# A change to a kernel

A Trainium2 kernel in raw Bass. Each change is traced through the code before it is run; then its result is given, and at the end why.

## The inputs

From the reference program:

~~~python
D_MODEL = 1024
BATCH = 1
SEQ = 1024
DEPTH = 1
MEM_LEN = 256
RWKV_HEAD_DIM = 64
RWKV_WIDTH = D_MODEL // 2
RWKV_HEADS = RWKV_WIDTH // RWKV_HEAD_DIM
DECAY_LORA = 64
ICLR_LORA = 64
GATE_LORA = 160
RWKV_IN = 3 * RWKV_WIDTH + DECAY_LORA + ICLR_LORA + GATE_LORA
RWKV_GN_EPS = 64e-5
DIFF_HEAD_DIM = 64
DIFF_WIDTH = D_MODEL - RWKV_WIDTH
DIFF_HEADS = DIFF_WIDTH // (2 * DIFF_HEAD_DIM)
DIFF_IN = 3 * DIFF_WIDTH
MIX_IN = RWKV_IN + DIFF_IN
Q_BLOCK = 128
CROSS_HEADS = 4
CROSS_HEAD_DIM = D_MODEL // CROSS_HEADS
N_EXPERTS = 32
TOP_K = 4
D_FF_EXPERT = D_MODEL
SWIGLU_LIMIT = 7.0
SWIGLU_ALPHA = 1.702
MOE_BLOCK = 128
NORM_EPS = 1e-5
kernel_name = 'hymba_rwkv7_diffattn_moe_layer'
_drawn_inputs = setup_inputs
def setup_inputs(seed: int = 0) -> dict:
    key = jax.random.key(seed)
    ks = iter(jax.random.split(key, 48))
    f32 = jnp.float32
    L, D, E, F = DEPTH, D_MODEL, N_EXPERTS, D_FF_EXPERT
    C, d = RWKV_WIDTH, DIFF_HEAD_DIM
    def normal(shape, scale):
        return scale * jax.random.normal(next(ks), shape, f32)
    def gain(shape):
        return 1.0 + 0.02 * jax.random.normal(next(ks), shape, f32)
    def uniform(shape, lo, hi):
        return jax.random.uniform(next(ks), shape, f32, lo, hi)
    return {
        'x': normal((BATCH, SEQ, D), 1.0),
        'mem': normal((BATCH, MEM_LEN, D), 1.0),
        'norm_mix_g': gain((L, D)),
        'w_in': normal((L, D, MIX_IN), D ** -0.5),
        'shift_mu': uniform((L, RWKV_IN), 0.0, 1.0),
        'w0': uniform((L, C), -4.0, 1.0),
        'w_decay_up': normal((L, DECAY_LORA, C), 0.5 * DECAY_LORA ** -0.5),
        'a0': normal((L, C), 0.1),
        'w_iclr_up': normal((L, ICLR_LORA, C), ICLR_LORA ** -0.5),
        'w_gate_up': normal((L, GATE_LORA, C), GATE_LORA ** -0.5),
        'k_k': 0.85 + normal((L, C), 0.02),
        'k_a': gain((L, C)),
        'r_k': normal((L, RWKV_HEADS, RWKV_HEAD_DIM), 0.1),
        'lnx_g': gain((L, C)),
        'lnx_b': normal((L, C), 0.01),
        'lambda_q1': normal((L, d), 0.1),
        'lambda_k1': normal((L, d), 0.1),
        'lambda_q2': normal((L, d), 0.1),
        'lambda_k2': normal((L, d), 0.1),
        'subln_g': gain((L, 2 * d)),
        'w_out': normal((L, D, D), D ** -0.5),
        'norm_cross_g': gain((L, D)),
        'norm_mem_g': gain((L, D)),
        'w_cq': normal((L, D, D), D ** -0.5),
        'w_ckv': normal((L, D, 2 * D), D ** -0.5),
        'w_co': normal((L, D, D), D ** -0.5),
        'norm_ffn_g': gain((L, D)),
        'w_router': normal((L, D, E), D ** -0.5),
        'b_router': normal((L, E), 0.01),
        'w1': normal((L, E, D, 2 * F), D ** -0.5),
        'b1': normal((L, E, 2 * F), 0.01),
        'w2': normal((L, E, F, D), F ** -0.5),
        'b2': normal((L, E, D), 0.01),
        'norm_final_g': gain((D,)),
    }
def setup_inputs(seed=0):
    import zlib
    import numpy as np
    out = dict(_drawn_inputs(seed))
    spreads = {}
    factors = {'k_k': 3.499,
     'lnx_b': 6.765,
     'norm_cross_g': 6.26,
     'norm_mem_g': 4.999,
     'b1': 44.927,
     'b2': 51.434,
     'norm_final_g': 8.076,
     'norm_ffn_g': 5.462,
     'b_router': 8.0}
    for name, (base, spread) in spreads.items():
        noise = np.random.default_rng([zlib.crc32(name.encode()), seed]).standard_normal(out[name].shape)
        drawn = base * np.exp(spread * noise) if base else spread * noise
        out[name] = __import__('jax').numpy.asarray(drawn.astype(out[name].dtype))
    for name, factor in factors.items():
        out[name] = (out[name] * factor).astype(out[name].dtype)
    return out
~~~

## The kernel

This version passes the check below. Parts that the changes do not touch are left out, as marked.

~~~python
from contextlib import ExitStack
import numpy as np
import concourse.bass as bass
from concourse import mybir
F32 = mybir.dt.float32
BF16 = mybir.dt.bfloat16
F32R = mybir.dt.float32r
I32 = mybir.dt.int32
U32 = mybir.dt.uint32
ALU = mybir.AluOpType
ACT = mybir.ActivationFunctionType
AX = mybir.AxisListType.X
P = 128
EPS = 1e-5
ds = bass.ds
class Steps:
    def __init__(self, sem, names, back=1):
        self.sem, self.names, self.start = sem, names, max(1, back * len(names))
# ... lines 19 to 21 left out
    def value(self, name, i=0):
        return i * len(self.names) + self.start + self.names.index(name) + 1
    def step(self, name):
        self.at %= len(self.names)
        assert self.names[self.at] == name, (self.names[self.at], name)
        self.at += 1
        return self.sem, 1
# ... lines 29 to 36 left out
    def sb(self, name, shape, dt=F32, side=None):
        return self.ctx.enter_context(self.nc.sbuf_tensor(f"{self.name}_{name}", shape, dt, side=side))
# ... lines 39 to 43 left out
        made = self.nc.alloc_semaphore(f"{self.name}_{name}")
        self.ctx.callback(Scope.spent.append, made)
        return made
    def steps(self, name, names, back=1):
        return Steps(self.sem(name), names, back)
# ... lines 49 to 61 left out
    made = S.steps("pool_made", ["zero", "ident"])
# ... lines 63 to 74 left out
def project_channels(nc, name, w, high, low, results, raw, w_in, factors=None, mu=None, also=(), behind=()):
    T = 1024
    per = len(results)
    with ExitStack() as ctx:
        S = scope(nc, ctx, name)
        w_high = S.sb("w_high", [P, 2, 8, P], F32R)
        w_low = S.sb("w_low", [P, 2, 8, P], F32R)
        product = S.ps("product", [P, 2, T])
        tiles = [f"tile{c}" for c in range(per)]
# ... lines 84 to 180 left out
    for name, source, n in wanted:
# ... lines 182 to 195 left out
    D, TT = 1024, 8
# ... lines 197 to 202 left out
        S = scope(nc, ctx, "front")
# ... lines 204 to 207 left out
        stage = S.sb("stage", [P, 2, 512])
# ... lines 209 to 217 left out
        product = S.ps("product", [P, 2, 512])
# ... lines 219 to 224 left out
        pe_steps = S.steps("pe", ["mem0", "mem1"] + [n for m in range(8) for n in [f"kv{m}"] + [f"turn{t}" for t in turns_after.get(m, [])]] +
                           [f"value{t}" for t in range(TT)])
# ... lines 227 to 230 left out
        dve_steps = S.steps("dve", ["mem_mean", "mem_rstd", "mem_rows0", "mem_rows1", "mean", "rstd", "rows0", "rows1"] +
                            [n for t in range(TT) for n in ([f"split{t - 6}"] if t >= 6 else []) + [f"low{t}"] + ([f"rows{t + 2}"] if t + 2 < TT else [])] +
                            ["q_scale", "k_scale", "cross_scale", "product0", "product1", "sums", "difference", "lambda"])
# ... lines 234 to 397 left out
def mixing(nc, I, u, across, high, low, qk_raw, qk_in, raw, both, bias, masks, C):
    H, T, B = 4, 1024, 8
# ... lines 400 to 421 left out
    square = blocks
    with ExitStack() as ctx:
        S = scope(nc, ctx, "mixing")
# ... lines 425 to 437 left out
        product = S.ps("product", [P, 2, 512])
# ... lines 439 to 457 left out
        raised = S.steps("raised", ["exp0", "exp1"], back=2)
# ... lines 459 to 486 left out
        with nc.Block() as block:
# ... lines 488 to 505 left out
            def _(pool):
                pool.sem_inc(ready.sem, ready.start)
                pool.sem_inc(masked.sem, masked.start)
                def follows():
                    pool.wait_ge(masked.sem, masked.so_far())
# ... lines 511 to 517 left out
                pool.wait_ge(taken.sem, taken.value("square", N - 1))
# ... lines 519 to 542 left out
                pool.affine_select(out=own[:], in_=own[:], compare_op=ALU.is_ge, fill=0.0, base=15,
                                   pattern=[[16, 8]], channel_multiplier=-1).then_inc(*masked.step("own2"))
                for l in range(4, 7):
# ... lines 546 to 550 left out
                    pool.affine_select(out=second, in_=second, compare_op=ALU.is_ge, fill=0.0, base=0,
                                       pattern=[[-2 * m, n], [0, m]], channel_multiplier=1).then_inc(*masked.step(f"l{l}_low"))
                    follows()
                    pool.affine_select(out=second, in_=second, compare_op=ALU.is_ge, fill=0.0, base=m - 1,
                                       pattern=[[2 * m, n], [0, m]], channel_multiplier=-1).then_inc(*masked.step(f"l{l}_high"))
# ... lines 556 to 896 left out
                    dve.wait_ge(taken.sem, taken.value("square", 8 * h + 7))
# ... lines 898 to 955 left out
                dve.tensor_scalar(root, root, 1e-12, None, ALU.max).then_inc(*dve_keys.step("floor"))
# ... lines 957 to 968 left out
def rwkv_keys(nc, u, a, kkn, root, spread, grow, C, attended, kept_rows):
    with ExitStack() as ctx:
        S = scope(nc, ctx, "keys")
# ... lines 972 to 977 left out
        raised = S.steps("raised", ["key0", "key1", "key2"])
# ... lines 979 to 1022 left out
def rwkv_chunks(nc, u, kka, kkn, fall, room, more_room, last_room, masks, gate, C, next_w, next_raw, next_in, behind, next_lhs, next_parts,
                kept_rows):
    corr_mask, level_mask, blocks, own = masks
    NCH, H, CT, M = 8, 8, 4, 64
    SIDE, GROUPS = 16, 8
# ... lines 1028 to 1034 left out
    with ExitStack() as ctx:
        S = scope(nc, ctx, "chunk")
# ... lines 1037 to 1039 left out
        corr_place, room = room
# ... lines 1041 to 1064 left out
        X = S.ps("made", [P, 4, 512])
        R = S.ps("solving", [P, 2, 512])
        Y = S.ps("output", [P, 2, 512])
        pe_steps = S.steps("products", names(("rhs0", 0), ("b", 3), ("solve0", 0), ("k", 2), ("state0", 0), ("turn", 1), ("rhs1", 0), ("turn_b", 1), ("solve1", 0),
                                             ("bonus", 3), ("state1", 0), ("p4", 1), ("keyed", 1), ("y", 0), ("q4", 1), ("read", 1), ("p5", 1),
                                             ("begun", 1), ("q5", 1), ("rows", -1),
                                             last=(("rhs0", 0), ("solve0", 0), ("state0", 0), ("rhs1", 0), ("solve1", 0), ("rows", -1), ("y", 0)),
                                             final=(("rows", -1),)), back=0)
# ... lines 1073 to 1078 left out
        dve_steps = S.steps("vector", names(("mask_b0", 3), ("mask_b1", 3), ("with_bonus", -2), ("gate", -2), ("add0", 0), ("state0", 0),
                                            ("mask_k0", 2), ("mask_k1", 2), ("part4", 1), ("part5", 1), ("inv", 1), ("invT", 1), ("sum", -1), ("mean", -1), ("subtract", -1),
                                            ("add1", 0), ("state1", 0), ("squares", -1), ("variance", -1), ("bonus", 3), ("centre", 4), ("rstd", -1), ("rows", -1),
                                            ("s4", 1), ("t4", 1), ("ab", 4), ("b", 4), ("a", 4), ("t5", 1), ("r", 4), ("k", 4),
                                            last=tuple((name, -1) for name in ("sum", "mean", "subtract", "squares", "variance")) +
                                            (("with_bonus", -2), ("gate", -2), ("add0", 0), ("state0", 0), ("rstd", -1), ("rows", -1)),
# ... lines 1085 to 1110 left out
        with nc.Block() as block:
# ... lines 1112 to 1148 left out
            def _(pool):
# ... lines 1150 to 1163 left out
                pool.affine_select(out=eye16[:], in_=eye16[:], compare_op=ALU.is_equal, fill=0.0, base=0,
                                   pattern=[[1, SIDE], [-1, SIDE]], channel_multiplier=0).then_inc(identity, 1)
                pool.wait_ge(identity, 2)
                pool.wait_ge(fitted.sem, fitted.end())
                def solve_blocks(n):
# ... lines 1169 to 1173 left out
                    for j in range(1, SIDE - 1):
                        rest = SIDE - 1 - j
                        product = outer[:, 0:rest * j].rearrange("p (i c) -> p i c", c=j)
# ... lines 1177 to 1199 left out
            def _(act):
# ... lines 1201 to 1226 left out
                def product(n, l):
# ... lines 1228 to 1242 left out
                def square(n):
# ... lines 1244 to 1303 left out
            def _(dve):
                dve.sem_inc(dve_steps.sem, dve_steps.start)
                dve.sem_inc(edges.sem, edges.start)
                def follows():
                    dve.wait_ge(dve_steps.sem, dve_steps.so_far())
# ... lines 1309 to 1372 left out
                def raised(n):
# ... lines 1374 to 1663 left out
def project_and_norm(nc, name, lhs, w, x, gain, C, load, high, low, raw, w_in, next_w, next_raw, next_in, begin_parts):
    D, T, COLS, TT = 1024, 1024, 256, 8
    PARTS = D // COLS
    LAST = PARTS - 1
    with ExitStack() as ctx:
        S = scope(nc, ctx, name)
        first = begin_parts(S)
# ... lines 1671 to 1677 left out
        product = S.ps("product", [P, 4, 512])
# ... lines 1679 to 1685 left out
        pe_steps = S.steps("pe", cells + [n for s in steps_of for n in ([cell(LAST, s)] if s < TT else []) +
                                          ([f"turn{s - 2}"] if 0 <= s - 2 < TT else [])])
# ... lines 1688 to 1690 left out
        dve_steps = S.steps("dve", [f"low{t}" for t in range(1, TT)] + ["w1"] +
                            [n for c in range(LAST) for n in [cell(c, t) for t in range(TT)] + ([f"w{c + 2}"] if c + 2 < PARTS else [])] +
                            [n for s in steps_of for n in ([cell(LAST, s)] if s < TT else []) +
                             ([f"mean{s - 1}"] if 0 <= s - 1 < TT else []) +
                             ([f"rest{s - 3}"] if 0 <= s - 3 < TT else []) +
                             ([f"rstd{s - 1}", f"rows{s - 1}"] if 0 <= s - 1 < TT else [])])
# ... lines 1697 to 1830 left out
def cross_attention(nc, qT, kT, v, arrived, oT, C, next_w, next_raw, next_in):
    H, M = 4, 256
    with ExitStack() as ctx:
        S = scope(nc, ctx, "cross")
# ... lines 1835 to 1845 left out
        raised = S.steps("raised", [f"exp{h}" for h in range(H)], back=2)
# ... lines 1847 to 1937 left out
NE, TOPK, T_ALL = 32, 4, 1024
WINDOW = 176
LEAST = 128
ENDS = (1, 2, 3, 9, 14, 18)
WIDTHS = (WINDOW, 168, 160, 144, 140, 132, LEAST)
FINAL = len(ENDS)
NEW = ENDS[-1]
WINDOWS = NE + TOPK * T_ALL // LEAST
SLOTS = 32 * 6
PITCH = T_ALL + 80
LISTED = -(-(NE * PITCH + SLOTS) // P) * P
ROWS = T_ALL + LISTED // P
# ... lines 1950 to 1961 left out
def project_norm_route(nc, I, across, x, h_rows, sum_rows, floors, listed, filled, pieces, loaded, high, low, raw, w_in, R, C):
    D, T, COLS, TT = 1024, 1024, 256, 8
# ... lines 1964 to 1968 left out
    with ExitStack() as ctx:
        S = scope(nc, ctx, "w_co")
# ... lines 1971 to 1973 left out
        chosen = S.sb("chosen", [P, TT, TOPK, NE])
# ... lines 1975 to 1977 left out
        larger = junk.rearrange("p (e f) -> p e f", f=NE)
        b1_rows = rows[0:NE].rearrange("p j n -> p (j n)")
        b2_rows = chosen[0:NE].rearrange("p t j e -> p (t j e)")
        sums, mean, root, rstd, total, lead = (S.sb(n, [P, TT]) for n in ("sums", "mean", "root", "rstd", "total", "lead"))
        weights = S.sb("weights", [P, 8, NE])
        base, number = (S.sb(n, [P, NE]) for n in ("base", "number"))
        room = S.sb("room", [P, NE])
        order_of, cap = S.sb("order_of", [P, NE]), S.sb("cap", [P, NE])
        earlier, ones = S.sb("earlier", [P, P]), S.sb("ones", [P, P])
        unused = S.sb("unused", [P, LISTED // P, 2], I32)
        logits, member = S.sb("logits", [P, TT, NE]), S.sb("member", [P, TT, NE])
        before = S.sb("before", [P, TT + 1, NE])
        best, index = S.sb("best", [P, TT, 8]), S.sb("index", [P, TT, 8], U32)
        index_f, dest = S.sb("index_f", [P, TT, TOPK]), S.sb("dest", [P, TT, TOPK])
        spot_at = S.sb("spot_at", [P, TT, TOPK], I32)
        place, spot = S.sb("place", [P, TT, NE]), S.sb("spot", [P, 2, TOPK, NE])
        counts, key, reverse = S.sb("counts", [P, NE]), S.sb("key", [P, NE]), S.sb("reverse", [P, NE])
        wider, less = spot[:].rearrange("p j k e -> p (j k) e")[:, 0:FINAL], S.sb("less", [P, NE])
        over, over_i = S.sb("over", [P, NE]), S.sb("over_i", [P, NE], I32)
        first = S.sb("first", [P, NE + 1])
        window, reach = (S.sb(n, [P, 1]) for n in ("window", "reach"))
# ... lines 1999 to 2004 stand in the diff
        counted = S.ps("counted", [P, 512])
        rank = counted[:, 0:2 * NE].rearrange("p (j e) -> p j e", e=NE)
# ... lines 2007 to 2016 stand in the diff
        order = [(c, t) for c in range(PAIRED) for t in range(TT)]
        for s in range(TT + 1):
            order += [(PAIRED, s)] if s < TT else []
            order += [(LAST, s - 1)] if s >= 1 else []
        def at(s, back, *names):
            return [f"{n}{s - back}" for n in names] if 0 <= s - back < TT else []
# ... lines 2023 to 2029 stand in the diff
                            [n for c in range(PAIRED) for n in [cell(c, t) for t in range(TT)] + [f"w{c + 2}"] +
                             (["bias_up", "bias_down", "linear", "none"] if c == 0 else [])] +
# ... lines 2032 to 2040 stand in the diff
                def part(c):
                    if c >= 2:
                        sp.wait_ge(dve_steps.sem, dve_steps.value(f"w{c - 2}"))
                    load_column_part(sp, w, raw, w_in, c, COLS)
# ... lines 2045 to 2048 left out
                sp.dma_start(base[:], row_to_all(I["b_router"][0])).then_inc(base_in, 16)
                sp.wait_ge(made.sem, made.value("place"))
                sp.dma_start(listed.rearrange("(p n) a -> p (n a)", p=P), unused[:].rearrange("p n a -> p (n a)")).then_inc(cleared, 16)
                part(2)
                part(3)
                sp.wait_ge(dve_steps.sem, dve_steps.value(f"w{LAST}"))
                sp.dma_start(gains, row_to_all(I["norm_ffn_g"][0])).then_inc(gain_in, 16)
# ... lines 2056 to 2064 stand in the diff
                    sp.dma_start(pieces[:, c].rearrange("p k n -> p (k n)").rearrange("p (k n) -> p k n", n=1024),
                                 I["w1"][0][ds(e, 1), c * 512:(c + 1) * 512, 0:1024].rearrange("a (k p) n -> p (a k) n", p=P)).then_inc(loaded[c], 16)
                sp.wait_ge(dve_steps.sem, dve_steps.value("floor_rows"))
                sp.dma_start(floors.rearrange("(t p) a -> t (p a)", p=P), R.floor_rows[:]).then_inc(R.floored, 16)
                for j in range(2):
                    sp.wait_ge(rows_out[j], 16 * (TT // 2))
            @block.scalar
            def _(act):
# ... lines 2073 to 2085 left out
                for s in steps_of:
# ... lines 2087 to 2090 left out
                    if 0 <= s - 1 < TT:
                        t = s - 1
                        act.wait_ge(dve_steps.sem, dve_steps.value(cell(LAST, t)))
                        if t >= 1:
                            act.wait_ge(act_steps.sem, act_steps.value(f"sum{t - 1}"))
                        act.activation(junk, x[:, t * D:(t + 1) * D], ACT.Square,
                                       accum_out=sums[:, t:t + 1]).then_inc(*act_steps.step(f"sum{t}"))
# ... lines 2098 to 2112 left out
                act.wait_ge(dve_steps.sem, dve_steps.value("sum"))
# ... lines 2114 to 2118 left out
                        act.wait_ge(dve_steps.sem, dve_steps.value("rank"))
# ... lines 2120 to 2124 left out
            def _(dve):
# ... lines 2126 to 2142 left out
                def follows():
                    dve.wait_ge(dve_steps.sem, dve_steps.so_far())
# ... lines 2145 to 2205 left out
                for s in steps_of:
# ... lines 2207 to 2212 left out
                    if s == 4:
                        dve.wait_ge(made.sem, made.end())
# ... lines 2215 to 2218 left out
                dve.memset(first[:], float(NE)).then_inc(*dve_steps.step("zero"))
                dve.wait_ge(raised, 1)
                dve.tensor_reduce(R.total[:], R.gate[:].rearrange("p (t j) -> p t j", j=TOPK), AX, ALU.add).then_inc(*dve_steps.step("sum"))
                follows()
                dve.tensor_tensor(R.floor[:], R.total[:], R.total[:], ALU.mult).then_inc(*dve_steps.step("square"))
                follows()
                dve.tensor_scalar(R.floor[:], R.floor[:], EPS, None, ALU.mult).then_inc(*dve_steps.step("floor"))
                dve.wait_ge(pe_steps.sem, pe_steps.value("count"))
                dve.scalar_tensor_tensor(key[:], count, float(NE), reverse[:], ALU.mult, ALU.add).then_inc(*dve_steps.step("key"))
                dve.tensor_copy(counts[:], count).then_inc(*dve_steps.step("count"))
                follows()
                dve.tensor_tensor(larger[:], key[:].unsqueeze(1).to_broadcast([P, NE, NE]),
                                  key[:].unsqueeze(2).to_broadcast([P, NE, NE]), ALU.is_gt).then_inc(*dve_steps.step("larger"))
                follows()
                dve.tensor_reduce(order_of[:], larger[:], AX, ALU.add).then_inc(*dve_steps.step("rank"))
# ... lines 2234 to 2243 stand in the diff
                dve.tensor_scalar(over_i[:], over[:], 0.0, None, ALU.max).then_inc(*dve_steps.step("over_int"))
                follows()
                dve.tensor_copy(over[:], over_i[:]).then_inc(*dve_steps.step("over_float"))
                follows()
                dve.tensor_tensor_scan(first[:, 1:NE + 1], ones[:, 0:NE], over[:], float(NE), ALU.mult, ALU.add).then_inc(*dve_steps.step("scan"))
                follows()
                dve.tensor_copy(R.windows[:], first[:, NE:NE + 1]).then_inc(*dve_steps.step("first"))
                dve.tensor_scalar(own[:], order_of[:], window[:, 0:1], None, ALU.is_equal).then_inc(*dve_steps.step("own"))
                dve.tensor_scalar(begun[:], first[:], window[:, 0:1], None, ALU.is_le).then_inc(*dve_steps.step("begun"))
                dve.scalar_tensor_tensor(origin[:], first[:, 0:NE], -float(LEAST), cap[:], ALU.mult, ALU.add).then_inc(*dve_steps.step("origin"))
                follows()
                dve.tensor_tensor(spilled[:], begun[:, 0:NE], begun[:, 1:NE + 1], ALU.subtract).then_inc(*dve_steps.step("spilled"))
# ... lines 2256 to 2258 left out
                dve.tensor_tensor(moved[:, 0, :], hot[:], number[:], ALU.mult).then_inc(*dve_steps.step("owner_of"))
                dve.scalar_tensor_tensor(moved[:, 1, :], origin[:], reach[:, 0:1], spilled[:], ALU.add, ALU.mult).then_inc(*dve_steps.step("source_of"))
                follows()
                dve.tensor_reduce(column[:, 0:2], moved[:], AX, ALU.add).then_inc(*dve_steps.step("columns"))
                follows()
                dve.scalar_tensor_tensor(column[:, 1:2], column[:, 0:1], float(PITCH), column[:, 1:2], ALU.mult, ALU.add).then_inc(*dve_steps.step("source"))
# ... lines 2265 to 2274 stand in the diff
                pe.sem_inc(pe_steps.sem, pe_steps.start)
                def products(c, t):
                    now = slice(t * P, (t + 1) * P)
                    n = order.index((c, t))
# ... lines 2279 to 2284 left out
                    to = product[:, n % 2, 0:COLS]
# ... lines 2286 to 2290 left out
                for c in range(PAIRED):
                    for t in range(TT):
                        products(c, t)
                    if c == 0:
                        pe.wait_ge(b_in, 32)
                        for n in range(24):
                            if n < 16:
                                source = b1_rows[:, (n // 2) * 256:(n // 2 + 1) * 256].rearrange("e (p two) -> e two p", two=2)[:, n % 2, :]
                            else:
                                source = b2_rows[:, (n - 16) * P:(n - 15) * P]
                            ins = pe.transpose(flipped[:, 0, n * NE:(n + 1) * NE], source, C.ident[0:NE, 0:NE])
                        ins.then_inc(*pe_steps.step("biases"))
                for s in steps_of:
# ... lines 2304 to 2325 left out
                    if 0 <= s - 5 < TT:
                        t = s - 5
                        if t == 0:
                            pe.wait_ge(made.sem, made.end())
                        pe.wait_ge(dve_steps.sem, dve_steps.value(f"before{t}"))
                        if t >= 1:
                            pe.wait_ge(dve_steps.sem, dve_steps.value(f"place{t - 1}"))
                        pe.matmul(rank[:, t % 2, :], earlier[:], member[:, t, :], start=True, stop=False)
                        pe.matmul(rank[:, t % 2, :], ones[:], before[:, t, :], start=False, stop=True).then_inc(*pe_steps.step(f"rank{t}"))
                pe.wait_ge(dve_steps.sem, dve_steps.value(f"place{TT - 1}"))
                pe.matmul(count, ones[:], before[:, TT, :], start=True, stop=True).then_inc(*pe_steps.step("count"))
                pe.wait_ge(dve_steps.sem, dve_steps.value("count"))
                pe.transpose(floor_turned, R.floor[:], C.ident[:]).then_inc(*pe_steps.step("floors"))
# ... lines 2339 to 2344 stand in the diff
                pool.memset(R.index[:], 0).then_inc(R.numbered, 1)
                pool.wait_ge(R.numbered, 1)
                for q in range(4):
                    pool.memset(R.quarter[32 * q:32 * q + 32, :], q).then_inc(R.numbered, 1)
                pool.wait_ge(R.numbered, 5)
                pool.memset(unused[:], 0).then_inc(*made.step("unused"))
                pool.iota(number[:], pattern=[[1, NE]], base=0, channel_multiplier=0,
                          allow_small_or_imprecise_dtypes=True).then_inc(*made.step("number"))
                pool.iota(room[:], pattern=[[PITCH, NE]], base=0, channel_multiplier=0,
                          allow_small_or_imprecise_dtypes=True).then_inc(*made.step("room"))
                pool.iota(reverse[:], pattern=[[-1, NE]], base=NE - 1, channel_multiplier=0,
                          allow_small_or_imprecise_dtypes=True).then_inc(*made.step("reverse"))
                pool.iota(R.pair[:, :, :, 0], pattern=[[4 * P, TT], [0, TOPK]], base=0, channel_multiplier=4).then_inc(*made.step("token"))
                pool.wait_ge(made.sem, made.value("unused"))
                pool.iota(unused[:, :, 0], pattern=[[4, LISTED // P]], base=4 * T_ALL, channel_multiplier=0).then_inc(*made.step("place"))
                pool.memset(ones[:], 1.0).then_inc(*made.step("ones"))
                pool.memset(earlier[:], 1.0).then_inc(*made.step("earlier"))
                pool.wait_ge(made.sem, made.so_far())
                pool.affine_select(out=earlier[:], in_=earlier[:], compare_op=ALU.is_ge, fill=0.0,
                                   base=-1, pattern=[[1, P]], channel_multiplier=-1).then_inc(*made.step("triangle"))
                pool.iota(window[:], pattern=[[0, 1]], base=-1, channel_multiplier=1,
# ... lines 2366 to 2371 stand in the diff
                    if 0 <= s - 5 < TT:
                        t = s - 5
                        pool.wait_ge(dve_steps.sem, dve_steps.value(f"at{t}"))
# ... lines 2375 to 2389 stand in the diff
                    pool.wait_ge(rows_out[j], 16 * (TT // 2))
# ... lines 2391 to 2396 stand in the diff
    N, GROUPS = WINDOW, SLOTS // 32
    RING = 6
    with ExitStack() as ctx:
        S = scope(nc, ctx, "experts")
        pairs, index, quarter, x, y, more = R.pairs, R.index, R.quarter, R.x, R.y, R.more
        pair_lead = pairs.bitcast(F32)
        going = S.sb("going", [P, 2, GROUPS], I32)
        xs = S.sb("xs", [P, 8, SLOTS])
# ... lines 2405 to 2410 left out
        yT = S.sb("yT", [P, 8, SLOTS])
# ... lines 2412 to 2415 left out
        tiles = [spare[:, t, :] for t in range(4)] + [more[:, t, :] for t in range(3)] + [piece3[:, 0]]
        junk = piece3[:, 1]
        fetched, before, totals, ended = (piece2[:, n] for n in range(4))
# ... lines 2419 to 2438 left out
        index_in, x_in, numbered, started, floored = R.index_in, R.x_in, R.numbered, R.started, R.floored
# ... lines 2440 to 2442 left out
        pe_steps = S.steps("multiplied", [f"up{u}" for u in range(UNITS)] + [f"down{n}" for n in range(8)], back=2)
# ... lines 2444 to 2453 left out
        dve_split = S.steps("split_low", ["hidden0", "hidden1", "w0", "w1", "hidden2", "w2", "w3", "w4", "w5", "hidden3", "w6", "w7", "token"], back=2)
        weighed, row_pair_in, row_bias_in, rows_added, last_added = (S.sem(n) for n in ("weighed", "row_pair_in", "row_bias_in", "rows_added", "last_added"))
        quarters = h_rows.rearrange("t (q n) -> (t q) n", q=4)
        sums = sum_rows.rearrange("t (q n) -> (t q) n", q=4)
        def number_of_windows(eng):
            return eng.value_load(R.windows[0:1, 0:1], min_val=NE, max_val=WINDOWS)
        def owner_of(eng, r):
            return eng.value_load(R.owner[0:1, ds(r + 1, 1)], min_val=0, max_val=NE - 1)
        def source_of(eng, r):
            return eng.value_load(R.source[0:1, ds(r + 1, 1)], min_val=0, max_val=LISTED - SLOTS)
        with nc.Block() as block:
            @block.sync
            def _(sp):
                def owner(r):
                    return sp.value_load(R.owner[0:1, ds(r + 1, 1)], min_val=0, max_val=NE - 1)
                def load_up(e, c, r):
                    sp.wait_ge(act_flat.sem, act_flat.value(f"flat{c // 2 * 4 + 3}", r - 1))
                    sp.dma_start(raw[c], I["w1"][0][ds(e, 1), c % 2 * 512:(c % 2 + 1) * 512, c // 2 * 1024:(c // 2 + 1) * 1024].rearrange("a (k p) n -> p (a k) n", p=P)).then_inc(loaded[c], 16)
                def load_down(e, c, r):
                    sp.wait_ge(pe_steps.sem, pe_steps.value("down7", r - 1))
                    sp.dma_start(raw[4 + c], I["w2"][0][ds(e, 1), c * 512:(c + 1) * 512, :].rearrange("a (k p) n -> p (a k) n", p=P)).then_inc(loaded[4 + c], 16)
                first = owner(0)
                load_up(first, 2, 0)
# ... lines 2477 to 2487 stand in the diff
                    load_up(following, 2, r + 1)
                    load_up(following, 3, r + 1)
                    beyond = owner(r + 2)
                    load_up(beyond, 0, r + 2)
                    load_up(beyond, 1, r + 2)
                    following = owner(r + 1)
                    load_down(following, 0, r + 1)
                    load_down(following, 1, r + 1)
                    return following
                def load_row_bias(e):
                    sp.dma_start(row_bias[:], I["b2"][0][ds(e, 1), :].partition_broadcast(P).rearrange("p a n -> p (a n)")).then_inc(row_bias_in, 16)
# ... lines 2499 to 2509 left out
                load_down(following, 0, last - 1)
                load_down(following, 1, last - 1)
                sp.wait_ge(added, 16 * COLUMN_GROUPS)
                sp.wait_ge(dve_split.sem, dve_split.value("token", last - 2))
                sp.wait_ge(last_added, 16)
                for t in range(TT):
                    if t == 7:
                        sp.wait_ge(act_flat.sem, act_flat.value("flat7", last - 1))
                    sp.dma_start(tiles[t], sum_rows[t * P:(t + 1) * P, :]).then_inc(summed[t], 16)
# ... lines 2519 to 2523 left out
            def _(pool):
                def gather(r, k):
                    size = 32 * GROUPS_OF[k]
                    row = source_of(pool, r)
                    for q in range(4):
                        pool.dma_start(pairs[32 * q:32 * q + 32, 0:GROUPS_OF[k], :], listed[ds(row, size), :].rearrange("(g j) a -> j g a", j=32),
                                       allow_slow_non_contiguous=True).then_inc(index_in, 16)
                    pool.wait_ge(index_in, r * 64 + 64)
                    pool.tensor_tensor(index[:, 0:GROUPS_OF[k]], pairs[:, 0:GROUPS_OF[k], 0], quarter[:, 0:GROUPS_OF[k]], ALU.add).then_inc(numbered, 1)
                    if isinstance(r, int) and r <= NEW:
                        pool.wait_ge(numbered, 4 * r + 7)
                    else:
                        pool.wait_ge(numbered, r + 3 * NEW + 7)
                    pool.wait_ge(dve_x.sem, dve_x.value("x", r - 1))
                    pool.sem_inc(held, 1)
# ... lines 2539 to 2544 stand in the diff
                    pool.sem_inc(held, 1)
                    pool.tensor_copy(going[:, 1, :], going[:, 0, :]).then_inc(numbered, 1)
                    pool.tensor_copy(leads[:], pair_lead[:, :, 1]).then_inc(numbered, 1)
                    pool.wait_ge(numbered, 4 * r + 9)
                    pool.sem_inc(held, 1)
                    pool.tensor_copy(going[:, 0, :], index[:]).then_inc(numbered, 1)
                    pool.wait_ge(numbered, 4 * r + 10)
# ... lines 2552 to 2557 left out
                def fetch_row_pairs(r):
                    if not isinstance(r, int):
                        pool.wait_ge(act_hidden.sem, act_hidden.value("exp", r - 1))
                        pool.wait_ge(dve_split.sem, dve_split.value("token", r - 1))
                    row = source_of(pool, r)
                    pool.dma_start(row_pair[:], listed[ds(row, P), :]).then_inc(row_pair_in, 16)
                def add_whole_rows(r, signal):
                    pool.wait_ge(weighed, r + 3)
                    pool.wait_ge(dve_split.sem, dve_split.value("token", r))
                    pool.sem_inc(held, 1)
                    pool.indirect_dma_start(sum_rows, bass.IndirectOffsetOnAxis(ap=row_token[:, 0:1], axis=0),
                                            y_row, None, compute_op=ALU.add).then_inc(signal, 16)
                pool.memset(going[:], 0).then_inc(numbered, 1)
                pool.wait_ge(numbered, 7)
# ... lines 2572 to 2577 stand in the diff
                    elif begin < NEW:
                        if begin > 1:
                            pool.wait_ge(added, 16 * groups_before(begin - 1, back))
                        keep_places(begin)
                        gather(begin + 1, following)
# ... lines 2583 to 2595 left out
                row = source_of(pool, last - 1)
                pool.dma_start(last_pair[:], listed[ds(row, P), :]).then_inc(last_in, 16)
                add_whole_rows(last - 2, last_added)
                pool.wait_ge(floored, 16)
                pool.wait_ge(dve_last.sem, dve_last.value("row"))
                pool.indirect_dma_start(last_stat[:, 0:1], None, floors,
# ... lines 2602 to 2606 left out
                pool.indirect_dma_start(fetched, None, sum_rows,
# ... lines 2608 to 2614 left out
            def _(act):
# ... lines 2616 to 2625 left out
                def square(t):
# ... lines 2627 to 2676 left out
                def window(r, w):
# ... lines 2678 to 2764 left out
            def _(dve):
# ... lines 2766 to 2815 left out
                    dve.tensor_scalar(row_token[:], row_pair[:, 0:1], 0.25, None, ALU.mult).then_inc(*dve_split.step("token"))
# ... lines 2817 to 2837 left out
                    dve.tensor_scalar(last_token[:, 0:1], last_pair[:, 0:1], 0.25, None, ALU.mult).then_inc(*dve_last.step("token"))
                    dve.wait_ge(dve_last.sem, dve_last.so_far())
                    dve.tensor_scalar(last_token[:, 1:2], last_token[:, 0:1], float(T_ALL - 1), None, ALU.min).then_inc(*dve_last.step("row"))
# ... lines 2841 to 2871 left out
                def window(r, back, k, following, first, last=False):
# ... lines 2873 to 2946 left out
            def _(pe):
# ... lines 2948 to 2982 left out
                def window(r, w, last=False):
# ... lines 2984 to 3028 left out
def build(nc, I, out, stop=99):
    C = Constants()
    Scope.spent = []
    with ExitStack() as top:
# ... lines 3033 to 3038 left out
        sum_rows = nc.dram_tensor("sum_rows", [ROWS, 1024], F32).ap()
        floors = nc.dram_tensor("floors", [T_ALL, 1], F32).ap()
# ... lines 3041 to 3050 left out
        with ExitStack() as mix:
# ... lines 3052 to 3065 left out
            with ExitStack() as c:
# ... lines 3067 to 3070 left out
                room = scope(nc, c, "r").sb("room", [P, 10240])
# ... lines 3072 to 3086 left out
        with ExitStack() as c:
            H = scope(nc, c, "hc")
# ... lines 3089 to 3109 left out
        R = Constants()
        R.pair = G.sb("pair", [P, 8, TOPK, 2], I32)
        R.weight = R.pair.bitcast(F32)
# ... lines 3113 to 3118 left out
        listed = nc.dram_tensor("listed", [LISTED, 2], I32).ap()
# ... lines 3120 to 3124 left out
        with ExitStack() as c:
            H = scope(nc, c, "w_co")
# ... lines 3127 to 3165 left out
~~~

## The check

Each version is built for the chip and then run in the instruction-level simulator with its race detector on. The run must end, and the outputs must be finite and agree with the reference within bounds. A version can fail by a data race, a semaphore race, a deadlock, NaN or inf, wrong values, a read of memory that it has not written, or a refusal by the build. The simulator fills memory that was never written with NaN and refuses most reads of bytes that still belong to an earlier tile.

## Change 1, to the kernel above

~~~diff
--- before.py
+++ after.py
@@ -1999,6 +1999,14 @@
         own, begun, hot, spilled = S.sb("own", [P, NE]), S.sb("begun", [P, NE + 1]), S.sb("hot", [P, NE]), S.sb("spilled", [P, NE])
         origin, moved = S.sb("origin", [P, NE]), S.sb("moved", [P, 2, NE])
         column, diagonal = S.sb("column", [P, 2]), S.sb("diagonal", [P, 2, TABLE])
+        token_of, border, corner = S.sb("token_of", [P, TT]), S.sb("border", [P, 5]), S.sb("corner", [P, 1])
+        free = place[:].rearrange("p t e -> p (t e)")
+        offset, below = free[:, 0:32], free[:, 32:64]
+        past = free[:, 64:104].rearrange("p (t n) -> p t n", n=5)
+        group, within, lowest = free[:, 104:112], free[:, 112:120], free[:, 120:128]
+        in_group = free[:, 128:176].rearrange("p (t g) -> p t g", g=6)
+        list_of, list_at = free[:, 184:216], free[:, 176:177]
+        within_all = free[:, 216:248]
         product = S.ps("product", [P, 2, 512])
         flipped = S.ps("flipped", [P, 2, D])
         logit = S.ps("logit", [P, 2, NE])
@@ -2007,10 +2015,11 @@
         count = counted[:, 2 * NE:3 * NE]
         table = counted[:, P:P + 2 * TABLE].rearrange("p (j w) -> p j w", w=TABLE)
         floor_turned = counted[0:TT, 512 - P:512]
+        first_tokens = counted[:, 272:278]
         b_in, router_in, base_in, gain_in = (S.sem(n) for n in ("b_in", "router_in", "base_in", "gain_in"))
         cleared, regrouped, scattered, raised = (S.sem(n) for n in ("cleared", "regrouped", "scattered", "raised"))
         rows_out = [S.sem(f"rows_out{j}") for j in range(2)]
-        made = S.steps("made", ["unused", "number", "room", "reverse", "token", "place", "ones", "earlier", "triangle", "window", "reach"])
+        made = S.steps("made", ["unused", "number", "room", "reverse", "token", "place", "ones", "earlier", "triangle", "window", "reach", "token_of", "border"] + [f"corner{q}" for q in range(4)])
         steps_of = range(TT + 5)
         def cell(c, t):
             return f"c{c}_{t}"
@@ -2023,7 +2032,7 @@
         pe_steps = S.steps("pe", [n for c in range(PAIRED) for n in [cell(c, t) for t in range(TT)] + (["biases"] if c == 0 else [])] +
                            [n for s in steps_of for n in at(s, 0, f"c{PAIRED}_") + at(s, 1, f"c{LAST}_") +
                             at(s, 3, "turn") + at(s, 4, "logits") + at(s, 5, "rank")] +
-                           ["count", "floors", "table"])
+                           ["count", "floors", "table", "first_tokens"])
         act_steps = S.steps("act", ["high0", "w0"] + [f"high{t}" for t in range(1, TT)] + [f"w{c}" for c in range(1, PARTS)] +
                             [n for s in steps_of for n in at(s, 2, "root") + at(s, 1, "sum") + at(s, 3, "out")])
         dve_steps = S.steps("dve", ["low0", "w0"] + [f"low{t}" for t in range(1, TT)] + ["w1"] +
@@ -2032,9 +2041,10 @@
                             [n for s in steps_of for n in at(s, 0, f"c{PAIRED}_") + at(s, 1, f"c{LAST}_") + at(s, 2, "mean", "rstd", "rows") +
                              at(s, 4, "logits", "best", "index", "float", "lead", "chosen", "member", "before") +
                              at(s, 5, "place", "spot", "dest", "at")] +
-                            ["zero", "sum", "square", "floor", "key", "count", "larger", "rank"] + [f"wider{n}" for n in range(FINAL)] + ["cap", "less", "over", "over_int",
+                            ["zero", "sum", "square", "floor", "key", "count", "larger", "rank"] + [f"wider{n}" for n in range(FINAL)] + ["list_of", "cap", "list_at", "less", "offset", "over", "over_int",
                              "over_float", "scan", "first", "own", "begun", "origin", "spilled", "hot", "owner_of", "source_of", "columns",
-                             "source", "diagonal0", "diagonal1", "owner_int", "source_int", "floor_rows"])
+                             "source", "diagonal0", "diagonal1", "below", "raised", "lowest", "past", "group", "within",
+                             "owner_int", "source_int", "in_group", "within_all", "tokens_in", "in_place0", "in_place1", "floor_rows"])
         with nc.Block() as block:
             @block.sync
             def _(sp):
@@ -2056,9 +2066,6 @@
                 for t in range(TT):
                     sp.wait_ge(regrouped, t + 1)
                     sp.dma_start(h_rows[t * P:(t + 1) * P, :], quarters[:, t % 2, :]).then_inc(rows_out[t % 2], 16)
-                for t in range(TT):
-                    sp.wait_ge(R.staged, t + 1)
-                    sp.dma_start(sum_rows[t * P:(t + 1) * P, :], R.stage[t]).then_inc(R.started, 16)
                 sp.wait_ge(dve_steps.sem, dve_steps.value("owner_int"))
                 e = sp.value_load(R.owner[0:1, ds(1, 1)], min_val=0, max_val=NE - 1)
                 for c in range(2):
@@ -2234,10 +2241,13 @@
                 follows()
                 for n in range(FINAL):
                     dve.tensor_scalar(wider[:, n, :], order_of[:], float(ENDS[n]), float(WIDTHS[n] - WIDTHS[n + 1]), ALU.is_lt, ALU.mult).then_inc(*dve_steps.step(f"wider{n}"))
+                dve.scalar_tensor_tensor(list_of, order_of[:], 0.0, room[:], ALU.is_equal, ALU.mult).then_inc(*dve_steps.step("list_of"))
                 follows()
                 dve.tensor_reduce(cap[:], wider.rearrange("p n e -> p e n"), AX, ALU.add).then_inc(*dve_steps.step("cap"))
+                dve.tensor_reduce(list_at, list_of, AX, ALU.add).then_inc(*dve_steps.step("list_at"))
                 follows()
                 dve.tensor_scalar(less[:], cap[:], -1.0 / LEAST, (LEAST - 1) / (2 * LEAST) - 1.0, ALU.mult, ALU.add).then_inc(*dve_steps.step("less"))
+                dve.tensor_scalar(offset, dest[:].rearrange("p t j -> p (t j)"), list_at, None, ALU.subtract).then_inc(*dve_steps.step("offset"))
                 follows()
                 dve.scalar_tensor_tensor(over[:], counts[:], 1.0 / LEAST, less[:], ALU.mult, ALU.add).then_inc(*dve_steps.step("over"))
                 follows()
@@ -2265,10 +2275,37 @@
                 follows()
                 for n in range(2):
                     dve.tensor_scalar(diagonal[:, n, :], C.ident[:, 0:TABLE], column[:, n:n + 1], None, ALU.mult).then_inc(*dve_steps.step(f"diagonal{n}"))
+                dve.tensor_scalar(below, offset, 0.0, 4.0 * PITCH * NE, ALU.is_lt, ALU.mult).then_inc(*dve_steps.step("below"))
+                follows()
+                dve.tensor_tensor(offset, offset, below, ALU.add).then_inc(*dve_steps.step("raised"))
+                follows()
+                dve.tensor_reduce(lowest, offset.rearrange("p (t j) -> p t j", j=TOPK), AX, ALU.min).then_inc(*dve_steps.step("lowest"))
+                follows()
+                dve.tensor_tensor(past, lowest.unsqueeze(2).to_broadcast([P, TT, 5]), border[:].unsqueeze(1).to_broadcast([P, TT, 5]),
+                                  ALU.is_ge).then_inc(*dve_steps.step("past"))
+                follows()
+                dve.tensor_reduce(group, past, AX, ALU.add).then_inc(*dve_steps.step("group"))
+                follows()
+                dve.scalar_tensor_tensor(within, group, -32.0, lowest, ALU.mult, ALU.add).then_inc(*dve_steps.step("within"))
                 dve.wait_ge(pe_steps.sem, pe_steps.value("table"))
                 dve.tensor_copy(R.owner[:], table[:, 0, :]).then_inc(*dve_steps.step("owner_int"))
                 dve.tensor_copy(R.source[:], table[:, 1, :]).then_inc(*dve_steps.step("source_int"))
+                follows()
+                dve.tensor_tensor(in_group, number[:, 0:6].unsqueeze(1).to_broadcast([P, TT, 6]), group.unsqueeze(2).to_broadcast([P, TT, 6]),
+                                  ALU.is_equal).then_inc(*dve_steps.step("in_group"))
+                dve.tensor_copy(within_all.rearrange("p (t q) -> p t q", q=4), within.unsqueeze(2).to_broadcast([P, TT, 4])).then_inc(*dve_steps.step("within_all"))
+                follows()
+                dve.tensor_tensor(in_group, in_group, token_of[:].unsqueeze(2).to_broadcast([P, TT, 6]), ALU.mult).then_inc(*dve_steps.step("tokens_in"))
+                for h in range(2):
+                    tiles = slice(4 * h, 4 * h + 4)
+                    dve.tensor_tensor(chosen[:, tiles].rearrange("p t q j -> p (t q) j"), number[:].unsqueeze(1).to_broadcast([P, 16, NE]),
+                                      within_all[:, 16 * h:16 * h + 16].unsqueeze(2).to_broadcast([P, 16, NE]),
+                                      ALU.is_equal).then_inc(*dve_steps.step(f"in_place{h}"))
                 dve.tensor_copy(R.floor_rows[:], floor_turned).then_inc(*dve_steps.step("floor_rows"))
+                dve.wait_ge(pe_steps.sem, pe_steps.value("first_tokens"))
+                dve.wait_ge(R.numbered, 5)
+                dve.tensor_scalar(R.index[:], first_tokens, corner[:, 0:1], None, ALU.add).then_inc(R.numbered, 1)
+                dve.wait_ge(R.numbered, 6)
                 dve.wait_ge(dve_steps.sem, dve_steps.end())
             @block.tensor
             def _(pe):
@@ -2339,6 +2376,11 @@
                 pe.wait_ge(dve_steps.sem, dve_steps.value("diagonal1"))
                 pe.matmul(table.rearrange("p j w -> p (j w)"), ones[:], diagonal[:].rearrange("p j w -> p (j w)"),
                           start=True, stop=True).then_inc(*pe_steps.step("table"))
+                for t in range(TT):
+                    if t % 4 == 0:
+                        pe.wait_ge(dve_steps.sem, dve_steps.value(f"in_place{t // 4}"))
+                    ins = pe.matmul(first_tokens, chosen[:, t].rearrange("p q j -> p (q j)"), in_group[:, t, :], start=(t == 0), stop=(t == TT - 1))
+                ins.then_inc(*pe_steps.step("first_tokens"))
             @block.gpsimd
             def _(pool):
                 pool.sem_inc(made.sem, made.start)
@@ -2366,6 +2408,13 @@
                           allow_small_or_imprecise_dtypes=True).then_inc(*made.step("window"))
                 pool.iota(reach[:], pattern=[[0, 1]], base=0, channel_multiplier=LEAST,
                           allow_small_or_imprecise_dtypes=True).then_inc(*made.step("reach"))
+                pool.iota(token_of[:], pattern=[[4 * P, TT]], base=-4 * T_ALL, channel_multiplier=4,
+                          allow_small_or_imprecise_dtypes=True).then_inc(*made.step("token_of"))
+                pool.iota(border[:], pattern=[[32, 5]], base=32, channel_multiplier=0,
+                          allow_small_or_imprecise_dtypes=True).then_inc(*made.step("border"))
+                pool.wait_ge(made.sem, made.value("border"))
+                for q in range(4):
+                    pool.memset(corner[32 * q:32 * q + 32, :], 4.0 * T_ALL + q).then_inc(*made.step(f"corner{q}"))
                 pool.wait_ge(made.sem, made.end())
                 pool.wait_ge(cleared, 16)
                 for s in range(2, TT + 5):
@@ -2375,15 +2424,6 @@
                         for j in range(TOPK):
                             pool.indirect_dma_start(listed, bass.IndirectOffsetOnAxis(ap=spot_at[:, t, j:j + 1], axis=0),
                                                     R.pair[:, t, j, :], None).then_inc(scattered, 16)
-                pool.wait_ge(dve_steps.sem, dve_steps.value("source_int"))
-                row = pool.value_load(R.source[0:1, ds(1, 1)], min_val=0, max_val=LISTED - SLOTS)
-                pool.wait_ge(scattered, 16 * TT * TOPK)
-                for q in range(4):
-                    pool.dma_start(R.pairs[32 * q:32 * q + 32], listed[ds(row, SLOTS), :].rearrange("(g j) a -> j g a", j=32),
-                                   allow_slow_non_contiguous=True).then_inc(R.index_in, 16)
-                pool.wait_ge(R.index_in, 64)
-                pool.wait_ge(R.numbered, 5)
-                pool.tensor_tensor(R.index[:], R.pairs[:, :, 0], R.quarter[:], ALU.add).then_inc(R.numbered, 1)
                 pool.wait_ge(R.numbered, 6)
                 pool.wait_ge(filled, 16 * 2 * len(range(T_ALL, ROWS, P)))
                 for j in range(2):
@@ -2391,6 +2431,7 @@
                 for g in range(GROUPS_OF[0]):
                     pool.indirect_dma_start(R.x[:, g, :], None, h_rows.rearrange("t (q n) -> (t q) n", q=4),
                                             bass.IndirectOffsetOnAxis(ap=R.index[:, g:g + 1], axis=0)).then_inc(R.x_in, 16)
+                pool.wait_ge(scattered, 16 * TT * TOPK)
 def experts(nc, I, x_all, h_rows, sum_rows, floors, listed, filled, spare, raw, loaded, gains, gain_in, summed, out, R, C):
     D, UNITS, TT = 1024, 8, T_ALL // P
     LIMIT, ALPHA = 7.0, 1.702
@@ -2477,11 +2518,14 @@
                 sp.wait_ge(x_in, 16 * GROUPS)
                 load_up(first, 3, 0)
                 sp.dma_start(gains[:], row_to_all(I["norm_final_g"])).then_inc(gain_in, 16)
+                for c in range(2):
+                    load_down(first, c, 0)
+                for t in range(TT):
+                    sp.wait_ge(R.staged, t + 1)
+                    sp.dma_start(sum_rows[t * P:(t + 1) * P, :], R.stage[t]).then_inc(started, 16)
                 second = owner(1)
                 for c in range(2):
                     load_up(second, c, 1)
-                for c in range(2):
-                    load_down(first, c, 0)
                 windows = number_of_windows(sp)
                 def load_window(r):
                     following = owner(r + 1)
@@ -2539,6 +2583,12 @@
                     for g in range(GROUPS_OF[k]):
                         pool.indirect_dma_start(x[:, g, :], None, quarters,
                                                 bass.IndirectOffsetOnAxis(ap=index[:, g:g + 1], axis=0)).then_inc(x_in, 16)
+                def first_leads():
+                    row = source_of(pool, 0)
+                    for q in range(4):
+                        pool.dma_start(pairs[32 * q:32 * q + 32], listed[ds(row, SLOTS), :].rearrange("(g j) a -> j g a", j=32),
+                                       allow_slow_non_contiguous=True).then_inc(index_in, 16)
+                    pool.wait_ge(index_in, 64)
                 def keep_places(r):
                     if not isinstance(r, int) or r > 0:
                         pool.wait_ge(act_hidden.sem, act_hidden.value("exp", r - 1))
@@ -2572,6 +2622,7 @@
                 windows = number_of_windows(pool)
                 for begin, end, back, now, following in stretches(windows - 1):
                     if begin == 0:
+                        first_leads()
                         keep_places(0)
                         gather(1, following)
                         pool.wait_ge(started, 16 * TT)
~~~

### Trace

1. Hunks in order.
   - Hunk 1: new SBUF tiles `token_of`, `border`, `corner`. Views of `place` through `free` at columns 0:32, 32:64, 64:104, 104:128, 128:176, 176:177, 184:216, 216:248.
   - Hunk 2: PSUM view `first_tokens = counted[:, 272:278]`. `made` gains six names.
   - Hunks 3 and 4: `pe_steps` gains `first_tokens`; `dve_steps` gains the new names.
   - Hunk 5: SP loses the eight `sum_rows` stores.
   - Hunks 6 and 7: DVE computes offset, group, within, `in_group` and `in_place0/1`, then writes `R.index`.
   - Hunk 8: PE runs eight matmuls into `first_tokens`.
   - Hunks 9 to 11: Pool gains iotas and memsets, loses the `R.pairs` fetch and the index add, and waits on `scattered` last.
   - Hunks 12 to 14: the experts SP does the stores after `load_down(first)`; Pool gains `first_leads`.

2. Views of `place`. [P, 8, 32] gives 256 columns and the highest view ends at 248. The ranges are disjoint: 0-63, 64-103, 104-111, 112-119, 120-127, 128-175, 176, 184-215, 216-247. Does an old read of `place` follow? `place{t}` feeds the spot and dest steps, which precede `zero` in `dve_steps`, and the first new write is `list_of`, many `follows()` later. PE's `place` waits are on the semaphore only. This closes.

3. DVE order by name. The list has "list_of", "cap", "list_at", "less", "offset", "over", and the code issues in that order. After the diagonals come below, raised, lowest, past, group, within, owner_int, source_int, in_group, within_all, tokens_in, in_place0, in_place1, floor_rows, again matching. `list_at` is separated from `list_of` and from `offset` by a `follows()`, and `below` reads an `offset` finished long before. `in_group` reads `group` and `number`, and `within_all` reads `within`; a `follows()` stands after `source_int`. `in_place0` reads `within_all` after another `follows()`. The pipeline hazards close.

4. Arithmetic. For the expert of rank 0, `list_at` is its `room`, PITCH times e. An offset of 0 gives group 0, within 0. An offset of 100 passes 32, 64, 96, so group 3, within 4. An offset of 191 gives group 5, within 31. An offset of 200 gives group 5, within 40, which matches no `number` 0..31. A negative offset gains 4·1104·32 = 141312 and matches nothing. One token contributes `4*token - 4096`, and `corner` adds 4096 + q; an empty slot gets 4096 + q, as `unused` and `quarter` gave. Row q*32+j of the matmul result equals the partition `32 * q + j` of the old fetch. The values stay small integers, exact in fp32. Values close.

5. Pool constants. `corner` is set in four memsets starting at partitions 0, 32, 64, 96; DVE waits `made.end()` at s == 4, before any use. `R.index`: DVE waits `R.numbered` at 5 (after the zero memset and four quarter memsets), then raises it to 6. Pool waits for 6 before the x gathers. In the experts, `going` makes it 7, as before. No increment is interchangeable there.

6. PE operands. `chosen[:, t]` is [P, 128] and `in_group[:, t, :]` is [P, 6], both SBUF fp32, with K = 128. The first has start=True, the last stop=True. `in_place0` is later than `tokens_in` on the counting semaphore, so `in_group` is final. `chosen` held `b2_rows` and the member sources; those reads ended steps before. No other accumulation group in `counted` is open, since `table` has start and stop together. The data close.

7. PSUM bank of `counted`. It is [P, 512] fp32, 2 KiB per partition, hence one bank holding rank (0:64), count (64:96), table (128 on), `first_tokens` (272:278) and `floor_turned` (`counted[0:TT, 512 - P:512]`, columns 384:512, partitions 0-7, quadrant 0). TABLE's definition is left out, so whether table ends by 272 is not shown.

8. Do PE and DVE meet in that bank? Old order: `table` is awaited, DVE copies owner, source and `floor_rows`, and PE has no further write. New order on DVE: `in_place0`, `in_place1`, then
   `dve.tensor_copy(R.floor_rows[:], floor_turned)`,
   and only afterwards `dve.wait_ge(pe_steps.sem, pe_steps.value("first_tokens"))`.
   On PE: at t = 0 it waits `in_place0` and writes `first_tokens` on partitions 0-127 for t = 0..3; at t = 4 it waits `in_place1` and writes for t = 4..7. None of these waits names `floor_rows`.

9. Could another edge order them? PE's waits cover DVE only up to `in_place1`, the instruction just before the copy. DVE's last PE wait before the copy is `table`. So completion of `in_place1` releases PE's matmuls 4 to 7 at the same moment as DVE proceeds to read the bank. The accesses have different columns but the same bank and the same quadrant 0.

10. Does disjoint column matter? The Trainium skill's page on PSUM states that a TensorE write with a VectorE read in one bank and 32-partition quadrant raises a collision even on disjoint columns, and that the hardware neither arbitrates nor stalls. The kernel itself keeps this rule elsewhere: rank alternates `t % 2`, yet PE waits `place{t - 1}`, and `floor_turned` waits for `count` although R.floor was ready earlier. The new pair lacks such a wait.

11. The owner and source copies. They read `table` before `in_place0`, and the increment of `in_place0` implies they are finished, so PE's t = 0 write is ordered after them. The read of `first_tokens` into `R.index` waits for the last matmul. Only the floor copy is exposed.

12. Experts, Pool. `first_leads` raises `index_in` by 64 and waits 64; `gather(1)` then waits 128, the same count as before. `listed` is complete, because `scattered` at 16·32 = 512 is waited on Pool at the end of the front. `keep_places(0)` then reads pairs and index, both written.

13. Experts, SP. The stores wait `R.staged` and raise `started` to 128, which Pool awaits as `16 * TT`. Where `R.stage[t]` lies and who raises `staged` are in left-out lines, so whether `load_down(first)` into `raw[4 + c]` could touch it cannot be settled here. No printed line makes a cycle: SP's loads 0 and 1 for `second` merely follow.

14. Weighing. The arithmetic, the semaphores and the operands close. The floor copy against the `first_tokens` matmuls is unordered in one bank, and both are released by the same step, so overlap is expected on an ordinary schedule. The forecast is a PSUM bank conflict, met in the front before the experts begin.

Verdict before the run: it fails with a data race (chance of passing: 14 in 100).

### Result

The version failed with a data race.

~~~text
PsumBankConflict: PSUM bank conflict (core 0): PE WRITE(w_co_counted) and the earlier DVE READ(w_co_counted) both use PSUM bank 7, partitions 0-31, and nothing orders them: the earlier instruction is DVE instruction #992 and engine PE is only synchronized with DVE instructions through #990.
Prior Instruction I-10964 : DVE TensorCopy out=[dt.float32@g_floor_rows_set:[[128, 8], [1, 128]]] in=[dt.float32@w_co_counted_set+384:[[512, 8], [1, 128]]]  update:S[w_co_dve]++1
Current Instruction I-12005 :  PE Matmult wait:S[w_co_dve]>=432 out=[dt.float32@w_co_counted_set+272:[[512, 128], [1, 6]]] in=[dt.float32@w_co_place_set+128:[[256, 128], [1, 6]], dt.float32@w_co_chosen_set:[[1024, 128], [1, 128]]] start_tensor_calc=True stop_tensor_calc=False tile_size=(128, 128) tile_position=(0, 0) 
~~~

## Trying a fix

Step 8 found this: DVE #992 is the `floor_rows` copy (column 384), and the PE matmul (column 272, `stop_tensor_calc=False`) is t = 0, whose wait, 432, is `in_place0`, #990. The copy must precede that step; moving it keeps PE's two waits.

~~~diff
--- before.py
+++ after.py
@@ -2045,5 +2045,5 @@
                              "over_float", "scan", "first", "own", "begun", "origin", "spilled", "hot", "owner_of", "source_of", "columns",
                              "source", "diagonal0", "diagonal1", "below", "raised", "lowest", "past", "group", "within",
-                             "owner_int", "source_int", "in_group", "within_all", "tokens_in", "in_place0", "in_place1", "floor_rows"])
+                             "owner_int", "source_int", "floor_rows", "in_group", "within_all", "tokens_in", "in_place0", "in_place1"])
         with nc.Block() as block:
             @block.sync
@@ -2291,4 +2291,5 @@
                 dve.tensor_copy(R.owner[:], table[:, 0, :]).then_inc(*dve_steps.step("owner_int"))
                 dve.tensor_copy(R.source[:], table[:, 1, :]).then_inc(*dve_steps.step("source_int"))
+                dve.tensor_copy(R.floor_rows[:], floor_turned).then_inc(*dve_steps.step("floor_rows"))
                 follows()
                 dve.tensor_tensor(in_group, number[:, 0:6].unsqueeze(1).to_broadcast([P, TT, 6]), group.unsqueeze(2).to_broadcast([P, TT, 6]),
@@ -2302,5 +2303,4 @@
                                       within_all[:, 16 * h:16 * h + 16].unsqueeze(2).to_broadcast([P, 16, NE]),
                                       ALU.is_equal).then_inc(*dve_steps.step(f"in_place{h}"))
-                dve.tensor_copy(R.floor_rows[:], floor_turned).then_inc(*dve_steps.step("floor_rows"))
                 dve.wait_ge(pe_steps.sem, pe_steps.value("first_tokens"))
                 dve.wait_ge(R.numbered, 5)
~~~

The copy still follows the wait for `table`, which comes after `floors` on PE, and the next `follows()` finishes it before `in_place0` can release t = 0. Names and issue order move together, so the step total is unchanged and no cycle arises. What remains is a fault that the first one hid: the later `sum_rows` stores rest on left-out lines for `R.stage` and `R.staged`. That is the main doubt. Chance of passing: 79 in 100.

The patched version stopped with an error in the simulator.

~~~text
ValueError: indirect scatter repeats destination indices within one instruction (index: positions) {4096: [13, 14, 15, 16, 17, 18, 19, 20, 21, 22, 23, 24, 25, 26, 27, 28, 29, 30, 31], 4097: [45, 46, 47, 48, 49, 50, 51, 52, 53, 54, 55, 56, 57, 58, 59, 60, 61, 62, 63], 4098: [77, 78, 79, 80, 81, 82, 83, 84, 85, 86, 87, 88, 89, 90, 91, 92, 93, 94, 95], 4099: [109, 110, 111, 112, 113, 114, 115, 116, 117, 118, 119, 120, 121, 122, 123, 124, 125, 126, 127]} with compute_op=add: trn2 combines the initial value with ONE of those positions' data, not all of them; destination indices must be unique within an indirect DMA
~~~

### A second try, on top of the first

The run got past the bank conflict, so that fault is gone and a hidden one shows. The message lists 4096 + q for positions 32q + 13 to 32q + 31: 19 empty slots per quarter share one row of an adding scatter. Step 4 accepted that value wrongly. The old `unused` iota has `pattern=[[4, LISTED // P]]`, so neighbouring empty slots named different rows, while `corner` gives all of them one. The Trainium skill's page on DMA says such repeats lose addends. Slot 32g + j needs 4096 + 4(32g + j) + q, and its token must subtract the same 4(32g + j). Widening `corner` supplies 128g + 4p, and -127q in the memset turns that into the slot term plus q. `lowest` supplies the token's slot.

~~~diff
--- before.py
+++ after.py
@@ -2000,5 +2000,5 @@
         origin, moved = S.sb("origin", [P, NE]), S.sb("moved", [P, 2, NE])
         column, diagonal = S.sb("column", [P, 2]), S.sb("diagonal", [P, 2, TABLE])
-        token_of, border, corner = S.sb("token_of", [P, TT]), S.sb("border", [P, 5]), S.sb("corner", [P, 1])
+        token_of, border, corner = S.sb("token_of", [P, TT]), S.sb("border", [P, 5]), S.sb("corner", [P, 7])
         free = place[:].rearrange("p t e -> p (t e)")
         offset, below = free[:, 0:32], free[:, 32:64]
@@ -2020,5 +2020,5 @@
         cleared, regrouped, scattered, raised = (S.sem(n) for n in ("cleared", "regrouped", "scattered", "raised"))
         rows_out = [S.sem(f"rows_out{j}") for j in range(2)]
-        made = S.steps("made", ["unused", "number", "room", "reverse", "token", "place", "ones", "earlier", "triangle", "window", "reach", "token_of", "border"] + [f"corner{q}" for q in range(4)])
+        made = S.steps("made", ["unused", "number", "room", "reverse", "token", "place", "ones", "earlier", "triangle", "window", "reach", "token_of", "border", "slots"] + [f"corner{q}" for q in range(4)])
         steps_of = range(TT + 5)
         def cell(c, t):
@@ -2044,5 +2044,5 @@
                             ["zero", "sum", "square", "floor", "key", "count", "larger", "rank"] + [f"wider{n}" for n in range(FINAL)] + ["list_of", "cap", "list_at", "less", "offset", "over", "over_int",
                              "over_float", "scan", "first", "own", "begun", "origin", "spilled", "hot", "owner_of", "source_of", "columns",
-                             "source", "diagonal0", "diagonal1", "below", "raised", "lowest", "past", "group", "within",
+                             "source", "diagonal0", "diagonal1", "below", "raised", "lowest", "past", "token_of", "group", "within",
                              "owner_int", "source_int", "floor_rows", "in_group", "within_all", "tokens_in", "in_place0", "in_place1"])
         with nc.Block() as block:
@@ -2284,4 +2284,5 @@
                 dve.tensor_tensor(past, lowest.unsqueeze(2).to_broadcast([P, TT, 5]), border[:].unsqueeze(1).to_broadcast([P, TT, 5]),
                                   ALU.is_ge).then_inc(*dve_steps.step("past"))
+                dve.scalar_tensor_tensor(token_of[:], lowest, -4.0, token_of[:], ALU.mult, ALU.add).then_inc(*dve_steps.step("token_of"))
                 follows()
                 dve.tensor_reduce(group, past, AX, ALU.add).then_inc(*dve_steps.step("group"))
@@ -2305,5 +2306,5 @@
                 dve.wait_ge(pe_steps.sem, pe_steps.value("first_tokens"))
                 dve.wait_ge(R.numbered, 5)
-                dve.tensor_scalar(R.index[:], first_tokens, corner[:, 0:1], None, ALU.add).then_inc(R.numbered, 1)
+                dve.scalar_tensor_tensor(R.index[:], first_tokens, corner[:, 0:1], corner[:, 1:7], ALU.add, ALU.add).then_inc(R.numbered, 1)
                 dve.wait_ge(R.numbered, 6)
                 dve.wait_ge(dve_steps.sem, dve_steps.end())
@@ -2413,7 +2414,9 @@
                 pool.iota(border[:], pattern=[[32, 5]], base=32, channel_multiplier=0,
                           allow_small_or_imprecise_dtypes=True).then_inc(*made.step("border"))
-                pool.wait_ge(made.sem, made.value("border"))
+                pool.iota(corner[:, 1:7], pattern=[[32 * 4, 6]], base=0, channel_multiplier=4,
+                          allow_small_or_imprecise_dtypes=True).then_inc(*made.step("slots"))
+                pool.wait_ge(made.sem, made.value("slots"))
                 for q in range(4):
-                    pool.memset(corner[32 * q:32 * q + 32, :], 4.0 * T_ALL + q).then_inc(*made.step(f"corner{q}"))
+                    pool.memset(corner[32 * q:32 * q + 32, 0:1], 4.0 * T_ALL - 127.0 * q).then_inc(*made.step(f"corner{q}"))
                 pool.wait_ge(made.sem, made.end())
                 pool.wait_ge(cleared, 16)
~~~

For an occupied slot the two slot terms cancel and leave 4 * token + q. An empty slot gets a row from 1024 to 1215, below `ROWS` = 1302, and no two of the 192 slots share one. All values are small integers. `token_of` changes after `lowest` and is read after later `follows()`. The tile grows by 24 bytes per partition. The unseen stage lines, and scatters of later windows onto the same spare rows, remain the doubt. Chance of passing: 72 in 100.

The patched version passed the check.

The run confirms the patch as a whole: the reported conflict and the repeated indices are both gone. It does not prove each hunk alone, and the patched version was not run on a chip. The patch cures both faults and keeps the computed `R.index`. It gives up only the place of the `floor_rows` copy beside the matmuls, an overlap that was itself the fault. The copy did not have to move, as the first try says it must: a PE wait for `floor_rows` before the t = 0 matmul would also order the pair. The fault that the first one hid lay in the computed indices, not in the `sum_rows` stores that the first try named.

## Why change 1 failed

Two accesses to one PSUM bank and quadrant by two engines need a wait between them. That is the rule of the Trainium skill's PSUM page, which gives the cost on a chip: status 1004 and mostly wrong reads. Before the change, PE's last write to this bank was `table`, which DVE awaited before the copy. A run on a chip could go wrong if the two overlap (not run).

The second rule is that the destination rows that one adding indirect scatter writes must be unique, since only one of the repeated additions lands. Before the change, the spread of the `unused` iota over the list protected the empty slots. Their rows lie at 1024 and above, outside the rows that the final `tiles` loads read, so a wrong output is not shown by the printed lines; the simulator refuses the scatter all the same. The adding scatter itself stands on left-out lines; that its indices come from `R.index` is read from the copy in `keep_places` and from the values in the message.

The trace in hindsight. Steps 8 to 10 decided the first failure. Step 9 dwelt on matmuls 4 to 7; the pair reported is t = 0, which step 8 had included. The weighing's "both are released by the same step" is false for t = 0, which `in_place0` releases.

Step 4 is false in "an empty slot gets 4096 + q, as `unused` and `quarter` gave". The old list gave 4096 + 4n + q, distinct over 192 neighbouring slots because LISTED // P is 278. The first failing run stopped before that mattered; the run of the first try stopped on it. Its "Values close" and the weighing's claim that the arithmetic closes fall with it.

The end of `table` (step 7) and the place of `R.stage` (step 13) rest on left-out lines. The patched version passed with both as they were, so in that run neither led to a failure.

To carry over. When a change adds a matmul output to a PSUM tensor that other views already share, list every VectorE or ScalarE read or write of that bank in the same 32-partition quadrants and find the wait that orders each against the new write; disjoint columns do not help. When a change computes indices that were once loaded, recount the unused entries too, and check that the destinations within one indirect scatter stay distinct.
